# A change to a kernel

A Trainium2 kernel in raw Bass. Each change is traced through the code before it is run; then its result is given, and at the end why.

## The inputs

From the reference program:

~~~python
D_MODEL = 1024
BATCH = 1
SEQ = 256
DEPTH = 1
DEC_BATCH = 8
DEC_SEQ = 1
PAST_LEN = 2048
PAGE_SIZE = 128
CONV_CH = 384
CONV_WIDTH = 31
DIL_GROUPS = ((128, 1), (512, 4), (2048, 16))
DIL_HPG = 4
DIL_HEAD_DIM = 32
DIL_HEADS = 12
DIL_WIDTH = 384
MOBA_HEADS = 4
MOBA_HEAD_DIM = 64
MOBA_WIDTH = 256
MOBA_BLOCK = 256
MOBA_TOP_K = 3
MOBA_Q_CHUNK = 32
FF_HIDDEN = 4 * D_MODEL
N_BRANCH = 3
REL_BUCKETS = 32
REL_MAX_EXACT = 16
REL_MAX_DIST = 2048
N_ATT_HEADS = DIL_HEADS + MOBA_HEADS
NORM_EPS = 1e-6
IN_COLS = 2 * CONV_CH + 3 * DIL_WIDTH + 3 * MOBA_WIDTH + N_BRANCH * D_MODEL
kernel_name = 'gated_parallel_conv_dilated_moba_decoder_step'
F32 = jnp.float32
~~~

The reference program's inputs, by name, type and shape:

~~~text
x_prompt: float32 [1, 256, 1024]
x_sample: float32 [8, 1, 1024]
state_conv: float32 [1, 8, 30, 384]
state_dil_k0: float32 [1, 8, 128, 4, 32]
state_dil_v0: float32 [1, 8, 128, 4, 32]
state_dil_k1: float32 [1, 8, 512, 4, 32]
state_dil_v1: float32 [1, 8, 512, 4, 32]
state_dil_k2: float32 [1, 8, 2048, 4, 32]
state_dil_v2: float32 [1, 8, 2048, 4, 32]
cache_k: float32 [1, 160, 128, 4, 64]
cache_v: float32 [1, 160, 128, 4, 64]
page_table: int32 [8, 16]
rel_bias: float32 [32, 16]
norm_mix_g: float32 [1, 1024]
w_in: float32 [1, 1024, 5760]
b_gate: float32 [1, 3072]
conv_w: float32 [1, 31, 384]
conv_b: float32 [1, 384]
conv_ln_g: float32 [1, 384]
conv_ln_b: float32 [1, 384]
w_conv_out: float32 [1, 384, 1024]
dil_qn_g: float32 [1, 32]
dil_kn_g: float32 [1, 32]
w_dil_out: float32 [1, 128, 1024]
moba_qn_g: float32 [1, 64]
moba_kn_g: float32 [1, 64]
w_moba_out: float32 [1, 256, 1024]
w_out: float32 [1, 1024, 1024]
norm_ffn_g: float32 [1, 1024]
w_ff1: float32 [1, 1024, 4096]
w_ff2: float32 [1, 4096, 1024]
~~~

## The kernel

This version passes the check below. Parts that the changes do not touch are left out, as marked.

~~~python
from contextlib import ExitStack
import concourse.bass as bass
import numpy as np
from concourse import mybir
F32 = mybir.dt.float32
F32R = mybir.dt.float32r
I32 = mybir.dt.int32
U32 = mybir.dt.uint32
ALU = mybir.AluOpType
ACT = mybir.ActivationFunctionType
AX = mybir.AxisListType
P = 128
# ... lines 13 to 15 left out
T = SEQ + NS
C, KC, TAPS = 384, 3, 31
HALO = TAPS - 1
# ... lines 19 to 44 left out
for _k, _w in (("ident", P), ("eps", 1), ("sub8", 1), ("ones", P), ("sum32", DH), ("sum64", DH),
# ... lines 46 to 54 left out
for _k, _w in (("g_mix", KD), ("g_ffn", KD), ("b_gate", 3 * KD), ("conv_w", KC * TAPS), ("conv_b", KC),
               ("ln_g", KC), ("ln_b", KC), ("dqn", 1), ("dkn", 1), ("mqn", 1), ("mkn", 1)):
# ... lines 57 to 64 left out
def shape_constants():
# ... lines 66 to 71 left out
    put("ones", np.ones((P, P)))
# ... lines 73 to 105 left out
def build_layer(nc, A, O):
# ... lines 107 to 109 left out
    with ExitStack() as ctx:
# ... lines 111 to 120 left out
        def sem(name):
            return ctx.enter_context(nc.semaphore(name))
# ... lines 123 to 125 left out
        squ = sb("squ", [P, 2, T])
        idle = squ[:, 0, 0:P]
# ... lines 128 to 142 left out
        uext = sb("uext", [P, KC, HALO + SEQ])
        usx = sb("usx", [P, KC, NS, TAPS])
        ca = sb("ca", [P, KC, T])
        cb = sb("cb", [P, KC, T])
        csq = sb("csq", [P, KC, T], at=uext_at)
# ... lines 148 to 178 left out
        pnm = sb("pnm", [P, 2, NS])
        rnd = sb("rnd", [P, NG * NS, HPG])
        rnm = sb("rnm", [P, 2, NS, MH])
        ln = sb("ln", [P, 128])
        rt = sb("rt", [P, 32])
        r32 = sb("r32", [32, NB])
        top = sb("top", [32, 8])
        topi = sb("topi", [32, 8], U32)
        selb = sb("selb", [32, NB])
        selT = sb("selT", [NB, 32])
        mc = sb("mc", [P, 64])
        dg = sb("dg", [64, 64])
        lmax = sb("lmax", [P, 32])
        gmx = sb("gmx", [P, 64])
        ssum = sb("ssum", [P, 64])
        rden = sb("rden", [P, 64])
        t1 = sb("t1", [P, NG, 32])
        t2 = sb("t2", [P, 2, 32])
        nmax = sb("nmax", [P, 16])
        psum_ = sb("psum_", [P, 16])
        pinv = sb("pinv", [P, 16])
        xs = sb("xs", [P, 3, D], at=el_at)
        ssx = sb("ssx", [P, 8])
        mtmp = sb("mtmp", [P, 2, 3, T], at=el_at)
        place[0] = second_half
        hs = [sb(f"hs{k}", [P, KD, T], F32R) for k in range(2)]
        as_ = [sb(f"as{k}", [P, FT, T], F32R) for k in range(2)]
        ws = [[sb(f"ws{k}_{s}", [P, KD, P], F32R) for s in range(4)] for k in range(2)]
        rinv = sb("rinv", [P, T])
        rl = sb("rl", [P, 2, T])
        ra = sb("ra", [P, 2, T])
        yT = sb("yT", [P, 2, T])
        ynat = sb("ynat", [P, 3 * KD, P], at=acts_at)
        fraw = [sb(f"fraw{s}", [P, 2 * D], at=raw_at + s * 2 * D * 4) for s in range(4)]
        wo_raw = [raw[2], sb("wo1", [P, 3 * D], at=qkv_at), sb("wo2", [P, 2 * D], at=el_at + 2048 * 4)]
        wo_lo = [rawlo[2], sb("wolo1", [P, 3 * D], F32R, at=qkv_at), sb("wolo2", [P, 2 * D], F32R, at=el_at + 2048 * 4)]
        ps = ctx.enter_context(nc.psum_tensor("ps", [P, 8, 512], F32))
        def cst(name, rows=P):
            return const[0:rows, OFF[name][0]:OFF[name][1]]
        def par(name, k=0):
            return param[:, POFF[name][0] + k:POFF[name][0] + k + 1]
        ident, ones = cst("ident"), cst("ones")
        ps_l = ps[:, 4:8, :].rearrange("p a b -> p (a b)")
        first_in, const_in, page_in, hot_in, small_in, state_in = (sem(n) for n in (
            "first_in", "const_in", "page_in", "hot_in", "small_in", "state_in"))
        unit_in = [sem(f"unit_in{u}") for u in range(3)]
        x_in = [sem(f"x_in{t}") for t in range(3)]
        w_in = [sem(f"w_in{s}") for s in range(3)]
        wo_in = [sem(f"wo_in{s}") for s in range(2)]
        kv_in = [sem(f"kv_in{s}") for s in range(3)]
        e_in = [sem(f"e_in{s}") for s in range(2)]
        fw_in = [sem(f"fw_in{s}") for s in range(4)]
        rows_out, sk_in, sv_in = sem("rows_out"), sem("sk_in"), sem("sv_in")
        tab_clear, tab_in = sem("tab_clear"), sem("tab_in")
        stored, conv_stored, copied, y_stored = sem("stored"), sem("conv_stored"), sem("copied"), sem("y_stored")
        x_squared, x_std, x_scaled, h_turned, h_ready = (sem(n) for n in (
            "x_squared", "x_std", "x_scaled", "h_turned", "h_ready"))
        x_turned, x_out_dve, x_out_act, idle_clear = (sem(n) for n in ("x_turned", "x_out_dve", "x_out_act", "idle_clear"))
        rows_made, bias_made, bias_copied = sem("rows_made"), sem("bias_made"), sem("bias_copied")
        idx_ready = sem("idx_ready")
        whi_ready, wlo_ready, hin_hi, m_hi = sem("whi_ready"), sem("wlo_ready"), sem("hin_hi"), sem("m_hi")
        m_sum, inv_ready = sem("m_sum"), sem("inv_ready")
        z_done, z_evac = sem("z_done"), sem("z_evac")
        sq_ready, ms_done, std_done, qn_done = sem("sq_ready"), sem("ms_done"), sem("std_done"), sem("qn_done")
        rstd_done, expanded = sem("rstd_done"), sem("expanded")
        q2_clear, q2_hi, q_split, pick_ready = sem("q2_clear"), sem("q2_hi"), sem("q_split"), sem("pick_ready")
# ... lines 245 to 250 stand in the diff
        rows_placed, route_ready, route_dot, sel_ready, sel_turned, selT_ready, sel_spread, sel_read = (sem(n) for n in (
            "rows_placed", "route_ready", "route_dot", "sel_ready", "sel_turned", "selT_ready", "sel_spread", "sel_read"))
        mc_ready, mc_turned, dg_ready, max_spread, sub_ready, exp_done, sum_ready, den_dot, den_read = (
            sem(n) for n in ("mc_ready", "mc_turned", "dg_ready", "max_spread", "sub_ready", "exp_done",
                             "sum_ready", "den_dot", "den_read"))
        pvd_done, pvm_done, so_ready = sem("pvd_done"), sem("pvm_done"), sem("so_ready")
        vo_ready, vt_done, vod_ready, vd_turned, smz_clear = (sem(n) for n in (
            "vo_ready", "vt_done", "vod_ready", "vd_turned", "smz_clear"))
        mean_done, xc_ready, csq_ready, var_done, cstd, cy_ready, cyn, csg, cact_ready = (sem(n) for n in (
            "mean_done", "xc_ready", "csq_ready", "var_done", "cstd", "cy_ready", "cyn", "csg", "cact_ready"))
        score_done, l_read, l_ready, p_exp, p_ready, pt_done, pt_evac, o_done, o_evac = (sem(n) for n in (
            "score_done", "l_read", "l_ready", "p_exp", "p_ready", "pt_done", "pt_evac", "o_done", "o_evac"))
        gate_ready, br_done, br_read, m_ready = sem("gate_ready"), sem("br_done"), sem("br_read"), sem("m_ready")
        wo_done, x1_ready, x1_squared, x1_added, x1_summed, x1_std = (sem(n) for n in (
            "wo_done", "x1_ready", "x1_squared", "x1_added", "x1_summed", "x1_std"))
        h_hi, h_lo = sem("h_hi"), sem("h_lo")
        hi_ready, lo_ready, ff_done, bank_free = (sem(n) for n in (
            "hi_ready", "lo_ready", "ff_done", "bank_free"))
        ahi_ready, ra_ready, a_ready = sem("ahi_ready"), sem("ra_ready"), sem("a_ready")
        y_added, y_turned, y_evac = sem("y_added"), sem("y_turned"), sem("y_evac")
        w_in_v = A["w_in"].rearrange("l (k p) n -> p (l k) n", p=P)
        w_co = A["w_conv_out"].rearrange("l (k p) n -> p (l k) n", p=P)
        w_do = A["w_dil_out"].rearrange("l (k p) n -> p (l k) n", p=P)
        w_mo = A["w_moba_out"].rearrange("l (k p) n -> p (l k) n", p=P)
        w_o = A["w_out"].rearrange("l (k p) n -> p (l k) n", p=P)
        w1_v = A["w_ff1"].rearrange("l (k p) n -> p (l k) n", p=P)
        w2_v = A["w_ff2"].rearrange("l (k p) n -> p (l k) n", p=P)
        NCH = 20
        BR0, BR1, WO0 = 15, 16, 17
        parts = [0] + [1] * 15 + [2] + [1] * 3
        arrived = [16 * sum(parts[k] for k in range(c % 3, c + 1, 3)) for c in range(NCH)]
        def raw3(c, tiles=raw):
            return tiles[c % 3][:, :].rearrange("p (k n) -> p k n", n=C)
        def out_part(k, tiles):
            return tiles[k][:, :].rearrange("p (k n) -> p k n", n=min(C, D - k * C))
        def rawb(c):
            return raw[c % 3][:, :].rearrange("p (k n) -> p k n", n=D)
        NAT = ([("q", U_MQ + t, 384 + P * t) for t in range(2)] + [("k", U_MK + t, 384 + P * t) for t in range(2)]
               + [("v", U_MV + t, 384 + P * t) for t in range(2)] + [("q", U_DQ + t, P * t) for t in range(3)]
               + [("v", U_DV + t, P * t) for t in range(3)] + [("k", U_DK + t, P * t) for t in range(3)]
               + [("s", t, 0) for t in range(3)] + [("u", t, P * t) for t in range(3)])
        N_V, N_U = 10, 16
        IT_SK, IT_V, ITEMS = NS, NS + 1, 2 * NS + 1
        SLOT = [0, 1, 2, 0, 1, 2, 0, 1] + [2] + [0, 1, 0, 1, 0, 1, 1, 0]
        kv_parts = [1] * 8 + [3] + [1] * 8
        kv_arrived = [16 * sum(kv_parts[k] for k in range(s + 1) if SLOT[k] == SLOT[s]) for s in range(ITEMS)]
        SPREAD_BANK = [4, 4, 5, 5] * 2 + [6, 4, 5, 6, 4, 5, 6, 4]
        SPREAD_WAITS = [0] * 4 + [2, 2, 4, 4] + [0, 6, 8, 9, 10, 11, 12, 13]
        NAT_AT = {3.5: (0, 1), 10: (2, 3), 11: (4,), 12: (5,), 15: (6, 7), 17: (8,), 18: (9,), 19: (10, 11),
                  20: (12,), 21: (13, 14), 21.5: (15, 16), 22: (17,), 22.5: (18,), 23: (19,), 25: (20,)}
        SPREAD_AT = {4: (0, 1, 2, 3), 13: (4, 5), 17: (6, 7), 26: (8, 9, 10), 28: (11, 12, 13), 29: (14, 15)}
        NEW_AT, ROUTE_AT, TURN_SEL_AT, SPREAD_SEL_AT, TURN_MAX_AT, SPREAD_MAX_AT, EXPS_AT = 24, 27, 27.5, 28, 30.5, 31, 31.5
        PLACE_AT, WARM_EXP_AT, AFFINE_AT = 22, 26, 42.5
        SCORES_AT = {31.5: 0, 33: 1, 38: 2}
        EXP_AT = {32.5: 0, 33.5: 1, 39.5: 2}
        SCALE_AT = {33: 0, 35: 1, 40: 2}
        TURN_AT = {34.5: 0, 37: 1, 41: 2}
# ... lines 308 to 314 stand in the diff
                 41: 15, 43: 16}
        s_d, s_m = DH ** -0.5, ME ** -0.5
        state = [(A[f"state_dil_k{g}"], A[f"state_dil_v{g}"], O[f"dk{g}_s"], O[f"dv{g}_s"]) for g in range(3)]
        def raw_unit(u, low=False):
            if u < NU:
                part = raw3(u // 3, rawlo if low else raw)
            else:
                part = out_part((u - NU) // 3, wo_lo if low else wo_raw)
            return part[:, :, u % 3 * P:(u % 3 + 1) * P]
        def weights1(slot, u):
            return fraw[slot][:, :].rearrange("p (k n) -> p k n", n=2 * P)[:, :, u * P:(u + 1) * P]
        def weights2(slot, u):
            return fraw[slot][:, u * D:(u + 1) * D].rearrange("p (k n) -> p k n", n=P)
        block = ctx.enter_context(nc.Block())
        def spread_bank(n):
            half = n % 2 * MW if n < NS else 0
            return ps[:, SPREAD_BANK[n], half:half + (MW if n < NS else 384)]
        def group_probs(g):
            return smz[:, g].rearrange("p (n c) -> p n c", c=260)[:, :, 0:256].rearrange("p n (r c) -> p n r c", c=16)[:, :, :, 0:MH]
        def gate_tile(i):
            return gates[:, (i + 2 * KD) % (3 * KD)]
        def taps_at(c):
            return ps[:, 2, c * SEQ:(c + 1) * SEQ]
        def tap_buffer(k):
            return rx[:, 0:SEQ] if k % 3 == 2 else squ[:, k % 3, 0:SEQ]
        HEADS = [(0, 1, 2, 3), (0, 1), (2, 3)]
        PARTS = [2 * sum(len(x) for x in HEADS[:b]) for b in range(4)]
        SUB = [P, SEQ, SEQ]
        def rows_of(b, tile):
            return tile.rearrange("p (h c) -> p h c", c=4 * SUB[b])
        def sections(b):
            n, w = len(HEADS[b]), SUB[b]
            for k in range(2 * n):
                lo = k % n * 4 * w + k // n * 3 * w
                yield k, el[b % 2][:, lo:lo + (w if k >= n else 3 * w)]
        def square(q):
            return rx[:, :] if q % 3 == 2 else squ[:, q % 3]
        def expand_bank(q):
            return (7, 6, 7)[q - BATCHES[BATCH[q]][0]]
        def reversed_tiles(ap):
            return ap.rearrange("p (t c) -> p t c", c=P)[:, :, ::-1]
        def load_bias(eng, b):
            w = SUB[b]
            rows = el[b % 2][:, :].rearrange("p (h g c) -> p h g c", g=4, c=w)
            for k, h in enumerate(HEADS[b]):
                src = bass.AP(scratch.tensor, h * TW + SEQ - w, [[1, P], [HPG * TW, 4], [1, w]])
                eng.dma_start(rows[:, k], src).then_inc(e_in[b % 2], 16)
        @block.sync
        def _(sp):
            xp = A["x_prompt"].rearrange("b (t p) d -> p (b t) d", p=P)
            sp.dma_start(xnat[0:NS, 2, :], A["x_sample"].rearrange("b t d -> (b t) d")).then_inc(x_in[2], 16)
            for t in range(2):
                sp.dma_start(xnat[:, t], xp[:, t]).then_inc(x_in[t], 16)
            def load(c):
                if c >= 3:
                    last = c - 3
                    if last < 15:
                        sp.wait_ge(z_done, 3 * last + 3)
                    if c in (BR0, WO0):
                        sp.wait_ge(pvm_done, NS - 1)
                if c == 0:
                    for u in range(3):
                        k = CHUNK_ORDER[0] * C + u * P
                        sp.dma_start(raw_unit(u), w_in_v[:, :, k:k + P]).then_inc(unit_in[u], 16)
                elif c < 15:
                    k = CHUNK_ORDER[c]
# ... lines 381 to 493 left out
            with sp.Fori(1, 3) as i:
                load_and_store(i, True)
            load_and_store(3, False)
            for m in (6, 7):
                store_y(m)
            sp.wait_ge(y_stored, 16 * 2 * KD)
            sp.wait_ge(stored, 16 * 16)
            sp.wait_ge(conv_stored, 16 * 3)
            sp.wait_ge(copied, 16 * (4 * NS + 2))
        @block.gpsimd
        def _(pool):
            pool.dma_start(ptab[:, :], A["page_rows"]).then_inc(page_in, 16)
            pool.dma_start(const[:, NFIRST:], A["const"][:, NFIRST:]).then_inc(const_in, 16)
            pool.dma_start(tab[0:BUCKETS, :], A["rel_bias"]).then_inc(hot_in, 16)
            pool.dma_start(tab[BUCKETS:BUCKETS + 4, :], A["group"]).then_inc(hot_in, 16)
            pool.memset(tabm[:, :], 0.0).then_inc(tab_clear, 1)
            pool.wait_ge(tab_clear, 1)
            for a in range(4):
                pool.dma_start(tabm[a * BUCKETS:(a + 1) * BUCKETS, a * MH:(a + 1) * MH],
                               A["rel_bias"][:, NG * HPG:]).then_inc(tab_in, 16)
            for g in range(NG):
                pool.dma_start(tabm[g * BUCKETS:(g + 1) * BUCKETS, 4 * MH + g * HPG:4 * MH + (g + 1) * HPG],
                               A["rel_bias"][:, g * HPG:(g + 1) * HPG]).then_inc(tab_in, 16)
            pool.wait_ge(idx_ready, 1)
            pages = [A[k].rearrange("l n (c r) h e -> (l n c) (r h e)", r=ROWS) for k in ("cache_k", "cache_v")]
            def load_kv(s):
                n = s - IT_V
                if s == 2:
                    pool.wait_ge(x_turned, 5)
                    pool.wait_ge(x_scaled, 3)
                elif 3 <= s < NS:
                    pool.wait_ge(kred_done, s - 2)
                elif n in (0, 1):
                    pool.wait_ge(kred_done, 7 + n)
                elif n in (2, 3, 4, 5):
                    pool.wait_ge(pvm_done, n - 1)
                elif n == 6:
                    pool.wait_ge(pvm_done, 6)
                elif n == 7:
                    pool.wait_ge(pvd_done, 1)
                n = s if s < IT_SK else s - IT_V
                pool.indirect_dma_start(kv[SLOT[s]][:, :], None, pages[s >= IT_V],
                                        bass.IndirectOffsetOnAxis(ap=pidx[:, n:n + 1], axis=0)
                                        ).then_inc(kv_in[SLOT[s]], 16)
            def low(u):
                pool.wait_ge(whi_ready, u + 1)
                pool.tensor_tensor(raw_unit(u, True), raw_unit(u), whi[u % WR][:, :, :].bitcast(F32), ALU.subtract
                                   ).then_inc(wlo_ready, 1)
            def new_products():
                pool.wait_ge(z_evac, U_B)
                pool.wait_ge(qn_done, len(QK))
                pool.tensor_tensor(pnd[:, :, :], qkv[:, U_DQ:U_DQ + 3, SEQ:T], qkv[:, U_DK:U_DK + 3, SEQ:T], ALU.mult).then_inc(new_prod, 1)
                pool.tensor_tensor(pnm[:, :, :], qkv[:, U_MQ:U_MQ + 2, SEQ:T], qkv[:, U_MK:U_MK + 2, SEQ:T], ALU.mult).then_inc(new_prod, 1)
                pool.wait_ge(new_prod, 2)
                a = pnd[:, :, :].rearrange("p g n -> p (g n)").unsqueeze(2).broadcast_to([P, NG * NS, HPG])
                b = cst("hmask").unsqueeze(1).broadcast_to([P, NG * NS, HPG])
                pool.tensor_tensor(rnd[:, :, :], a, b, ALU.mult).then_inc(new_ready, 1)
                a = pnm[:, :, :].unsqueeze(3).broadcast_to([P, 2, NS, MH])
                b = cst("mmask").rearrange("p (t h) -> p t h", t=2).unsqueeze(2).broadcast_to([P, 2, NS, MH])
                pool.tensor_tensor(rnm[:, :, :, :], a, b, ALU.mult).then_inc(new_ready, 1)
            def gate_sample():
                pool.wait_ge(z_evac, U_G)
                pool.tensor_tensor(usx[:, :, :, HALO], ca[:, :, SEQ:T], cb[:, :, SEQ:T], ALU.mult).then_inc(u_ready, 1)
            def gate_prompt(c):
                pool.tensor_tensor(uext[:, c, HALO:], ca[:, c, 0:SEQ], cb[:, c, 0:SEQ], ALU.mult).then_inc(u_ready, 1)
            def add_tap(k):
# ... lines 560 to 565 stand in the diff
                    add_tap(k)
                if u == 0:
                    pool.dma_start(hot[:, :], A["hot"]).then_inc(hot_in, 16)
                    pool.memset(uext[:, :, 0:HALO], 0.0).then_inc(padded, 1)
                    pool.memset(sdp[:, NG * 32:], 0.0).then_inc(padded, 1)
# ... lines 571 to 576 stand in the diff
                if u == U_G + 3:
                    new_products()
                if u == U_G + 2:
                    gate_sample()
                    gate_prompt(0)
                if u == U_G + 3:
                    gate_prompt(1)
                    gate_prompt(2)
        @block.tensor
        def _(pe):
            def warm(bank, n):
                for _ in range(n):
                    pe.matmul(ps[:, bank, 0:P], idle, idle, start=True, stop=True)
            def turn_x():
                pe.wait_ge(first_in, 16)
                pe.wait_ge(x_in[2], 16)
                for i in range(KD):
                    ins = pe.transpose(ps[:, 4, i * NS:(i + 1) * NS], xnat[0:NS, 2, i * P:(i + 1) * P], ident[0:NS, 0:NS])
                ins.then_inc(x_turned, 1)
                for t in range(2):
                    pe.wait_ge(x_in[t], 16)
                    for i in range(KD):
                        at = i % 2 * SEQ + t * P
                        ins = pe.transpose(ps[:, i // 2, at:at + P], xnat[:, t, i * P:(i + 1) * P], ident)
                        if t and i % 2:
                            ins.then_inc(x_turned, 1)
            def turn_h(i):
                if i == 0:
                    pe.wait_ge(x_out_dve, 1)
                    pe.wait_ge(x_out_act, 1)
                    pe.wait_ge(x_scaled, 3)
                elif i == 4:
                    pe.wait_ge(x_out_act, 2)
                elif i == 5:
                    pe.wait_ge(x_out_dve, 3)
                elif i == 7:
                    pe.wait_ge(h_ready, 1)
                for t, n in ((2, NS), (0, P), (1, P)):
                    ins = pe.transpose(ps[:, H_BANK[i], t * P:t * P + n], xs[0:n, t, i * P:(i + 1) * P], ident[0:n, 0:n])
                ins.then_inc(h_turned, 1)
            def bias_tables():
                pe.wait_ge(const_in, 16)
                pe.wait_ge(hot_in, 48)
                pe.wait_ge(q_split, 2)
                pe.matmul(ps[0:16, 2, 0:TW], tab[:, :], hot[0:BUCKETS + 4, OH_TOE:OH_TOE + TW],
                          start=True, stop=True).then_inc(bias_made, 1)
                pe.wait_ge(tab_in, 16 * (4 + NG))
                for m in range(ROWS // 4):
                    pe.matmul(ps[:, 3, m * 16:(m + 1) * 16], hot[:, OH_MOBA + m * P:OH_MOBA + (m + 1) * P],
                              tabm[:, 0:4 * MH], start=True, stop=True)
                pe.matmul(ps[:, 3, 64:64 + NG * HPG], hot[0:NG * BUCKETS, OH_DIL:OH_DIL + P],
                          tabm[0:NG * BUCKETS, 4 * MH:], start=True, stop=True)
                pe.matmul(ps[:, 3, 76:92], ones[0:1, :], tab[0:1, :], start=True, stop=True).then_inc(bias_made, 1)
            def exact(out, u, ready, between=None):
                pe.wait_ge(whi_ready, u + 1)
                for k in range(KD):
                    if ready is not None:
                        pe.wait_ge(ready, k + 1)
                    for a in range(2):
                        pe.matmul(out, whi[u % WR][:, k], acts[a][:, k], start=k + a == 0, stop=False)
                if between is not None:
                    extras(between)
                pe.wait_ge(wlo_ready, u + 1)
                for k in range(KD):
                    ins = pe.matmul(out, raw_unit(u, True)[:, k], acts[0][:, k], start=False, stop=k == KD - 1)
                return ins
# ... lines 643 to 702 left out
                lo, hi = (384, 640) if n < NS else (0, 384)
                sel = pickq[:, n % NS:n % NS + 1].broadcast_to([2 * DH, P])
                pe.matmul(spread_bank(n), sel, q2[:, lo:hi], start=True, stop=True).then_inc(qb_done, 1)
            def new_logits():
                pe.wait_ge(new_ready, 2)
                pe.wait_ge(nat_evac, N_U - 1)
                pe.matmul(ps[:, 3, 256:352], ones, rnd[:, :, :].rearrange("p a b -> p (a b)"), start=True, stop=True)
                for t in range(2):
                    ins = pe.matmul(ps[:, 3, 352:384], ones, rnm[:, t].rearrange("p a b -> p (a b)"),
                                    start=t == 0, stop=t == 1)
                ins.then_inc(new_dot, 1)
            def route():
                pe.wait_ge(route_ready, 1)
                pe.wait_ge(new_read, 4)
                pe.matmul(ps[0:32, 3, 384:392], rt[:, :], cst("blk"), start=True, stop=True).then_inc(route_dot, 1)
            def turn_selection():
                pe.wait_ge(sel_ready, 1)
                pe.transpose(ps[0:NB, 3, 392:424], selb[:, :], ident[0:32, 0:32]).then_inc(sel_turned, 1)
            def spread_selection():
                pe.wait_ge(selT_ready, 1)
                pe.matmul(ps[:, 3, 424:456], cst("blkT", NB), selT[:, :], start=True, stop=True).then_inc(sel_spread, 1)
            def turn_max():
                pe.wait_ge(sel_read, 1)
                pe.wait_ge(mc_ready, 2)
                pe.transpose(ps[0:64, 3, 256:384], mc[:, :], ident).then_inc(mc_turned, 1)
            def spread_max():
                pe.wait_ge(dg_ready, 1)
                pe.matmul(ps[:, 3, 384:448], ones[0:64, :], dg[:, :], start=True, stop=True).then_inc(max_spread, 1)
            def denominators():
                pe.wait_ge(sum_ready, 2)
                pe.wait_ge(cstd, 1)
                pe.matmul(ps[:, 2, 0:64], ones, ssum[:, :], start=True, stop=True).then_inc(den_dot, 1)
            def values_dilated():
                pe.wait_ge(sv_in, 16 * NG)
                pe.wait_ge(padded, 2)
                pe.wait_ge(l_read, 3)
                for half in range(2):
                    for g in range(NG):
                        for j in range(4):
                            n = 4 * half + j
                            ins = pe.matmul(ps[j * DH:(j + 1) * DH, 5, half * P:(half + 1) * P],
                                            sdp[:, g * 32 + 4 * n:g * 32 + 4 * n + DH], stv[:, g, n],
                                            start=g == 0, stop=g == NG - 1, tile_position=(0, j * DH))
                ins.then_inc(pvd_done, 1)
            def turn_dilated():
                pe.wait_ge(pt_evac, 12)
                for half in range(2):
                    ins = pe.matmul(ps[:, 6, 16 * half:16 * half + 16], vod[:, half * P:(half + 1) * P], cst("pick16"),
                                    start=True, stop=True)
                ins.then_inc(vd_turned, 1)
            def values_moba(n):
                it = IT_V + n
                if n == 0:
                    pe.wait_ge(exp_done, 4)
                elif n == 4:
                    pe.wait_ge(vo_ready, 1)
                pe.wait_ge(kv_in[SLOT[it]], kv_arrived[it])
                vv = kv[SLOT[it]][:, :].rearrange("p (r c) -> p r c", c=MW)
                for r in range(ROWS):
                    j, at = r % 4, n % 4 * 256 + 16 * r
                    ins = pe.matmul(ps[j * DH:j * DH + 16, 3, 256:512], smz[:, n // 4, at:at + 16], vv[:, r],
                                    start=n % 4 == 0 and r < 4, stop=n % 4 == 3 and r >= ROWS - 4, tile_position=(0, j * DH))
                ins.then_inc(pvm_done, 1)
            def turn_sums(g):
                pe.wait_ge(vo_ready, g + 1)
                for half in range(2):
                    at = half * 32 + 16 * g
# ... lines 770 to 786 stand in the diff
                    pe.wait_ge(conv_done, 1)
                    pe.wait_ge(qn_done, len(QK))
                elif b == 1:
                    pe.wait_ge(l_read, 1)
                else:
                    pe.wait_ge(pt_evac, 8)
                w, qs = SUB[b], slice(P if b else 0, SEQ if b else P)
                out = ps_l.rearrange("p (h g c) -> p h g c", g=4, c=w)
                for g in range(NG):
                    for k, h in enumerate(HEADS[b]):
                        r = slice(h * DH, (h + 1) * DH)
                        pe.matmul(out[:, k, g], qkv[r, U_DQ + g, qs], qkv[r, U_DK + g, 0:w], start=True, stop=True)
                for k, h in enumerate(HEADS[b]):
                    r = slice(h % 2 * ME, (h % 2 + 1) * ME)
                    ins = pe.matmul(out[:, k, 3], qkv[r, U_MQ + h // 2, qs], qkv[r, U_MK + h // 2, 0:w], start=True, stop=True)
                ins.then_inc(score_done, 1)
            def turn_probs(b):
                pe.wait_ge(p_ready, PARTS[b + 1])
                if b == 1:
                    pe.wait_ge(o_evac, 1)
                elif b == 0:
                    pe.wait_ge(l_read, 2)
                else:
                    pe.wait_ge(vod_ready, 1)
                for c in range(16):
                    ins = pe.transpose(ps[:, 4 + c // 4, c % 4 * P:(c % 4 + 1) * P], el[b % 2][:, c * P:(c + 1) * P], ident)
                    if c % 4 == 3:
                        ins.then_inc(pt_done, 1)
            def values_prompt(t):
                pe.wait_ge(pt_evac, 12 if t else 4)
                def turned(h, g, k):
                    b = 1 + h // 2 if t else 0
                    c = (h % 2 * 8 + 2 * g if t else 4 * h + g) + k
                    return el[b % 2][:, c * P:(c + 1) * P]
                steps = [(g, k) for g in range(NG) for k in range(t + 1)]
                for i, (g, k) in enumerate(steps):
                    for h in range(HPG):
                        pe.matmul(ps[h * DH:(h + 1) * DH, 4, 0:P], vnat[:, k, g * P + h * DH:g * P + (h + 1) * DH],
                                  turned(h, g, k), start=i == 0, stop=i == len(steps) - 1, tile_position=(0, h * DH))
                for pair in range(2):
                    for k in range(t + 1):
                        for e in range(2):
                            h = 2 * pair + e
                            ins = pe.matmul(ps[e * ME:(e + 1) * ME, 4, (1 + pair) * P:(2 + pair) * P],
                                            vnat[:, k, 384 + h * ME:384 + (h + 1) * ME], turned(h, 3, k),
                                            start=k == 0, stop=k == t, tile_position=(0, e * ME))
                ins.then_inc(o_done, 1)
            def branches(i):
                if i == 0:
                    pe.wait_ge(so_ready, 2)
                    pe.wait_ge(o_evac, 2)
                    pe.wait_ge(z_evac, NU)
                    pe.wait_ge(w_in[BR1 % 3], arrived[BR1])
                if i >= 2:
                    pe.wait_ge(br_read, i - 1)
                b0 = 3 * (i % 2)
                cols = slice(i * P, (i + 1) * P)
                pe.matmul(ps[:, b0, 0:T], rawb(BR1)[:, 0, cols], oT[:, 0], start=True, stop=True)
                for t in range(2):
                    pe.matmul(ps[:, b0 + 1, 0:T], rawb(BR1)[:, 1 + t, cols], oT[:, 1 + t], start=t == 0, stop=t == 1)
                if i == 0:
                    pe.wait_ge(cact_ready, 1)
                    pe.wait_ge(w_in[BR0 % 3], arrived[BR0])
                for t in range(KC):
                    ins = pe.matmul(ps[:, b0 + 2, 0:T], rawb(BR0)[:, t, cols], ca[:, t], start=t == 0, stop=t == KC - 1)
                ins.then_inc(br_done, 1)
            def project_out(i):
# ... lines 854 to 856 left out
            def sum_x1():
                pe.wait_ge(x1_added, KD - 2)
                pe.matmul(ps[:, 0, 0:T], ones, rx[:, :], start=True, stop=False)
                pe.wait_ge(x1_squared, KD)
                pe.matmul(ps[:, 0, 0:T], ones, squ[:, (KD - 1) % 2], start=False, stop=True).then_inc(x1_summed, 1)
# ... lines 862 to 869 left out
            def extras(at):
# ... lines 871 to 908 left out
                if at == MEAN_CONV_AT:
                    conv_mean()
                if at == VAR_CONV_AT:
                    conv_var()
                if at == DEN_AT:
# ... lines 914 to 963 left out
        def _(sc):
# ... lines 965 to 1009 left out
            def take(j):
# ... lines 1011 to 1035 left out
                elif j < U_G:
                    sc.copy(ca[:, j - U_A], z).then_inc(z_evac, 1)
# ... lines 1038 to 1067 left out
            def place_rows():
                sc.wait_ge(qn_done, len(QK))
                sc.copy(ps[:, 7, 0:64], bias[:, 0:64])
                sc.copy(ps[:, 7, 64:64 + KC * TAPS], param[:, POFF["conv_w"][0]:POFF["conv_w"][1]]).then_inc(rows_placed, 1)
# ... lines 1072 to 1087 left out
            def conv_square():
                sc.wait_ge(xc_ready, KC)
                sc.activation(csq[:, :, :], cb[:, :, :], ACT.Square).then_inc(csq_ready, 1)
            def conv_deviation():
                sc.wait_ge(var_done, 1)
                sc.activation(rx[:, :], ps[:, 2, 0:T], ACT.Sqrt, bias=cst("eps"), scale=1.0 / C).then_inc(cstd, 1)
            def conv_affine():
                sc.wait_ge(cy_ready, 1)
                for t in range(KC):
                    sc.activation(ca[:, t], cb[:, t], ACT.Identity, bias=par("ln_b", t), scale=par("ln_g", t)
                                  ).then_inc(cyn, 1)
                sc.wait_ge(cyn, KC)
                sc.activation(csq[:, :, :], ca[:, :, :], ACT.Sigmoid).then_inc(csg, 1)
            def tap(k):
                w = param[:, POFF["conv_w"][0] + 2 * TAPS + k:POFF["conv_w"][0] + 2 * TAPS + k + 1]
                src = uext[:, 2, k:k + SEQ]
                if k == 0:
                    sc.wait_ge(u_ready, KC + 1)
                    sc.wait_ge(padded, 1)
                    sc.activation(ca[:, 2, 0:SEQ], src, ACT.Identity, bias=par("conv_b", 2), scale=w).then_inc(conv_step[2], 1)
                    return
                if k >= 4:
                    sc.wait_ge(conv_step[2], k - 2)
# ... lines 1111 to 1130 left out
            for j in range(NU):
# ... lines 1132 to 1138 left out
                for at in (j, j + 0.5):
# ... lines 1140 to 1163 left out
                    if at == MEAN_CONV_AT:
                        conv_square()
                    if at == VAR_CONV_AT:
# ... lines 1167 to 1192 left out
            for i in range(KD):
# ... lines 1194 to 1197 left out
                else:
                    if i >= 3:
                        sc.wait_ge(x1_added, i - 2)
                    sc.activation(squ[:, i % 2], xT[:, i], ACT.Square).then_inc(x1_squared, 1)
# ... lines 1202 to 1242 left out
        def _(v):
# ... lines 1244 to 1253 left out
            v.tensor_scalar(pidx[:, :], ptab[:, :], float(PAGE // ROWS), cst("sub8"), ALU.mult, ALU.add
# ... lines 1255 to 1293 left out
            def sum_heads(n):
                v.wait_ge(prod_done, n + 1)
                v.tensor_reduce(sm[:, n], kv[SLOT[n]][:, :].rearrange("p (a e) -> p a e", e=ME), AX.X, ALU.add
                                ).then_inc(kred_done, 1)
            def score_state(lo, hi):
# ... lines 1299 to 1304 left out
                if hi == NS:
                    v.wait_ge(prod_done, 2 * NS)
                    v.tensor_reduce(ps[:, 5, 0:96], stk[:, :, :, :].rearrange("p g n (h e) -> p (g n h) e", e=DH), AX.X,
                                    ALU.add).then_inc(kred_done, 1)
            def taps(lo, hi):
                w = param[:, POFF["conv_w"][0]:POFF["conv_w"][1]].rearrange("p (c k) -> p c k", c=KC)
                for k in range(lo, hi):
                    for c in range(2):
                        src, acc = uext[:, c, k:k + SEQ], taps_at(c)
                        if k == 0:
                            v.wait_ge(u_ready, KC + 1)
                            v.wait_ge(padded, 1)
                            v.wait_ge(nat_evac, N_U)
                            v.tensor_scalar(acc, src, w[:, c, 0:1], par("conv_b", c), ALU.mult, ALU.add
                                            ).then_inc(conv_step[c], 1)
                        else:
                            v.wait_ge(conv_step[c], k)
                            v.scalar_tensor_tensor(ca[:, c, 0:SEQ] if k == TAPS - 1 else acc, src, w[:, c, k:k + 1], acc,
                                                   ALU.mult, ALU.add).then_inc(conv_step[c], 1)
            def sample_taps():
# ... lines 1325 to 1327 left out
                w = ps[:, 7, 64:64 + KC * TAPS].rearrange("p (c k) -> p c k", c=KC)
                for c in range(KC):
                    step(v.tensor_tensor(usx[:, c], usx[:, c], w[:, c:c + 1, :].broadcast_to([P, NS, TAPS]), ALU.mult))
                taken = ps[:, 7, 160:160 + KC * NS].rearrange("p (c n) -> p c n", c=KC)
                step(v.tensor_reduce(taken, usx[:, :, :, :], AX.X, ALU.add))
                b = param[:, POFF["conv_b"][0]:POFF["conv_b"][1]].unsqueeze(2).broadcast_to([P, KC, NS])
                v.tensor_tensor(ca[:, :, SEQ:T], taken, b, ALU.add).then_inc(conv_done, 1)
# ... lines 1335 to 1338 left out
            def new_rows():
                v.wait_ge(new_dot, 1)
                v.wait_ge(bias_copied, 2)
                for g in range(4):
                    cols = slice(g * 32, g * 32 + 32)
                    v.scalar_tensor_tensor(nh(ln[:, cols]), nh(ps[:, 3, 256 + g * 32:288 + g * 32]), s_d if g < NG else s_m,
                                           rows_n(76 + 4 * g, 4), ALU.mult, ALU.add).then_inc(new_read, 1)
            def route_sums():
                v.wait_ge(kred_done, NS)
                v.tensor_reduce(rt[:, :].rearrange("p (n h) -> p n h", h=MH),
                                sm[:, :, :].rearrange("p n (r h) -> p n h r", h=MH), AX.X, ALU.add).then_inc(route_ready, 1)
                v.wait_ge(route_ready, 1)
                v.wait_ge(rows_placed, 1)
                step(v.scalar_tensor_tensor(sm[:, :, :], sm[:, :, :], s_m,
                                            ps[:, 7, 0:64].unsqueeze(1).broadcast_to([P, NS, 64]), ALU.mult, ALU.add))
            def state_logits():
                v.wait_ge(kred_done, NS + 1)
                for g in range(NG):
                    cols = slice(g * 32, g * 32 + 32)
                    ins = v.scalar_tensor_tensor(nh(sd[:, cols]), nh(ps[:, 5, cols]), s_d, rows_n(64 + 4 * g, 4),
                                                 ALU.mult, ALU.add)
# ... lines 1360 to 1363 left out
            def select_blocks():
# ... lines 1365 to 1372 left out
                step(v.tensor_reduce(some, same.rearrange("p (k b) -> p b k", b=NB), AX.X, ALU.add))
                v.tensor_scalar(selb[:, :], some, -NEG, NEG, ALU.mult, ALU.add).then_inc(sel_ready, 1)
# ... lines 1375 to 1377 left out
            def cache_maxima():
# ... lines 1379 to 1381 left out
                v.tensor_tensor(m4, m4, mask, ALU.add).then_inc(sel_read, 1)
# ... lines 1383 to 1404 left out
            def sample_sums():
                v.wait_ge(exp_done, 4)
                v.tensor_reduce(ssum[:, 0:32], sd.rearrange("p (g m) -> p m g", g=NG), AX.X, ALU.add
                                ).then_inc(sum_ready, 1)
                for g in range(2):
                    ins = v.tensor_reduce(nh(ssum[:, 32 + 16 * g:48 + 16 * g]), group_probs(g).rearrange("p n r h -> p n h r"),
                                          AX.X, ALU.add)
                ins.then_inc(sum_ready, 1)
                step(v.tensor_reduce(lmax[:, :], ln[:, 0:96].rearrange("p (g m) -> p m g", g=NG), AX.X, ALU.add))
            def sample_denominators():
                v.wait_ge(den_dot, 1)
                v.tensor_tensor(gmx[:, 0:32], ps[:, 2, 0:32], lmax[:, :], ALU.add)
                v.tensor_tensor(gmx[:, 32:64], ps[:, 2, 32:64], ln[:, 96:128], ALU.add).then_inc(den_read, 1)
                v.wait_ge(den_read, 1)
                step(v.reciprocal(rden[:, :], gmx[:, :]))
            def outputs_dilated():
# ... lines 1421 to 1424 left out
                step(v.tensor_reduce(lmax[:, :], t1[:, :, :].rearrange("p g m -> p m g"), AX.X, ALU.add))
                step(v.tensor_tensor(lmax[:, :], lmax[:, :], ps[:, 6, 0:32], ALU.add))
# ... lines 1427 to 1429 left out
                v.tensor_reduce(oT[:, 0, SEQ:T], nh(lmax[:, :]), AX.X, ALU.add).then_inc(so_ready, 1)
            def outputs_moba():
# ... lines 1432 to 1436 left out
                step(v.tensor_tensor(t2[:, :, :], t2[:, :, :], ps[:, 3, 0:64].rearrange("p (t m) -> p t m", t=2), ALU.add))
# ... lines 1438 to 1440 left out
                v.tensor_reduce(oT[:, 1:3, SEQ:T], t2v, AX.X, ALU.add).then_inc(so_ready, 1)
            def conv_center():
                v.wait_ge(conv_step[2], TAPS)
                v.wait_ge(mean_done, 1)
                for t in range(KC):
                    v.scalar_tensor_tensor(cb[:, t], ps[:, 2, 0:T], -1.0 / C, ca[:, t], ALU.mult, ALU.add
                                           ).then_inc(xc_ready, 1)
            def conv_scale():
                v.wait_ge(cstd, 1)
                step(v.reciprocal(rx[:, :], rx[:, :]))
                v.tensor_tensor(cb[:, :, :], cb[:, :, :], rx[:, :].unsqueeze(1).broadcast_to([P, KC, T]), ALU.mult
                                ).then_inc(cy_ready, 1)
            def conv_swish():
                v.wait_ge(csg, 1)
                v.tensor_tensor(ca[:, :, :], ca[:, :, :], csq[:, :, :], ALU.mult).then_inc(cact_ready, 1)
            def prompt_logits(b):
# ... lines 1457 to 1460 left out
                v.scalar_tensor_tensor(e[:, :, 0:3 * w], z[:, :, 0:3 * w], s_d, e[:, :, 0:3 * w], ALU.mult, ALU.add)
                v.scalar_tensor_tensor(e[:, :, 3 * w:], z[:, :, 3 * w:], s_m, e[:, :, 3 * w:], ALU.mult, ALU.add
# ... lines 1463 to 1528 left out
            taps(28, TAPS)
# ... lines 1530 to 1536 left out
            def merge(i):
# ... lines 1538 to 1546 left out
                step(v.tensor_tensor(mt[:, 0], mt[:, 0], mt[:, 1], ALU.add))
                v.tensor_tensor(mt[:, 0], mt[:, 0], mt[:, 2], ALU.add).then_inc(m_sum, 1)
# ... lines 1549 to 1566 left out
            for i in range(KD):
                v.wait_ge(wo_done, i + 1)
                v.tensor_tensor(xT[:, i], xT[:, i], ps[:, 6 + i % 2, 0:T], ALU.add).then_inc(x1_ready, 1)
                if i:
                    low_x1(i - 1)
                if i >= 2:
# ... lines 1573 to 1575 left out
                    v.tensor_tensor(rx[:, :], rx[:, :], squ[:, (i - 1) % 2], ALU.add).then_inc(x1_added, 1)
# ... lines 1577 to 1604 left out
            def add_residual(i, m):
                v.wait_ge(ff_done, i * 8 + 4 * m + 40)
                v.tensor_tensor(yT[:, m:m + 1], xT[:, bass.ds(i * 2 + m, 1)], ps[:, 4 + m:5 + m, 0:T], ALU.add
# ... lines 1608 to 1625 left out
def kernel(**inputs):
# ... lines 1627 to 1632 left out
    a["param"] = np.concatenate(
        [cols(inputs["norm_mix_g"], KD), cols(inputs["norm_ffn_g"], KD), cols(inputs["b_gate"], 3 * KD),
         np.asarray(inputs["conv_w"])[0].reshape(TAPS, KC, P).transpose(2, 1, 0).reshape(P, KC * TAPS),
         cols(inputs["conv_b"], KC), cols(inputs["conv_ln_g"], KC), cols(inputs["conv_ln_b"], KC)]
# ... lines 1637 to 1649 left out
~~~

## The check

Each version is built for the chip and then run in the instruction-level simulator with its race detector on. The run must end, and the outputs must be finite and agree with the reference within bounds. A version can fail by a data race, a semaphore race, a deadlock, NaN or inf, wrong values, a read of memory that it has not written, or a refusal by the build. The simulator fills memory that was never written with NaN and refuses most reads of bytes that still belong to an earlier tile.

## Change 1, to the kernel above

~~~diff
--- before.py
+++ after.py
@@ -245,6 +245,7 @@
         nat_done, nat_evac = sem("nat_done"), sem("nat_evac")
         qb_done, prod_done, kred_done = sem("qb_done"), sem("prod_done"), sem("kred_done")
         padded, u_ready, conv_done, tap_ready = sem("padded"), sem("u_ready"), sem("conv_done"), sem("tap_ready")
+        conv_summed = sem("conv_summed")
         conv_step = [sem(f"conv_step{c}") for c in range(KC)]
         dve = sem("dve_step")
         new_prod, new_ready, new_dot, new_read = sem("new_prod"), sem("new_ready"), sem("new_dot"), sem("new_read")
@@ -308,7 +309,8 @@
         VALUES_AT = {35.5: 0, 42: 1}
         SUM_AT = {32.5: 0, 33.5: 1, 35: 2, 36.5: 3, 37.5: 4, 39: 5, 42.5: 6, 43: 7}
         DIL_AT, TURN_DIL_AT, TURN_SUM_AT = 40.5, 42, 44
-        MEAN_CONV_AT, VAR_CONV_AT, DEN_AT = 39.5, 41.5, 43.5
+        MEAN_CONV_AT, VAR_CONV_AT, DEN_AT = 40, 41.5, 43.5
+        MEAN_SUM_AT, VAR_SUM_AT = 40, 41
         TAP_AT = {23 + k / 2: k for k in range(TAPS)}
         ADD_AT = {26 + k: tuple(x for x in (2 * k, 2 * k + 1) if 0 < x < TAPS) for k in range((TAPS + 1) // 2)}
         KV_AT = {2: 0, 3: 1, 5: 2, 10: 3, 13: 4, 16: 5, 18: 6, 21: 7, 25: 9, 28: 10, 35: 11, 36: 12, 37: 13, 38: 14,
@@ -560,6 +562,10 @@
                 pool.wait_ge(tap_ready, k)
                 pool.wait_ge(conv_step[2], k)
                 pool.tensor_tensor(ca[:, 2, 0:SEQ], ca[:, 2, 0:SEQ], tap_buffer(k), ALU.add).then_inc(conv_step[2], 1)
+            def conv_sum(k, tiles):
+                pool.tensor_tensor(squ[:, k], tiles[:, 0], tiles[:, 1], ALU.add).then_inc(conv_summed, 1)
+                pool.wait_ge(conv_summed, 2 * k + 1)
+                pool.tensor_tensor(squ[:, k], squ[:, k], tiles[:, 2], ALU.add).then_inc(conv_summed, 1)
             for u in range(NU + KD):
                 low(u)
                 for k in ADD_AT.get(u, ()):
@@ -571,6 +577,14 @@
                     pool.memset(q2[:, :].bitcast(F32), 0.0).then_inc(q2_clear, 1)
                 if u in KV_AT:
                     load_kv(KV_AT[u])
+                if u == MEAN_SUM_AT:
+                    pool.wait_ge(conv_done, 1)
+                    for c in range(KC):
+                        pool.wait_ge(conv_step[c], TAPS)
+                    conv_sum(0, ca)
+                if u == VAR_SUM_AT:
+                    pool.wait_ge(csq_ready, 1)
+                    conv_sum(1, csq)
                 if u == 32:
                     pool.wait_ge(qb_done, 2 * NS)
                     pool.memset(smz[:, :, :], 0.0).then_inc(smz_clear, 1)
@@ -770,17 +784,11 @@
                     ins = pe.matmul(ps[:, 3, at:at + 16], vo[:, half * P:(half + 1) * P], cst("pick4"), start=True, stop=True)
                 ins.then_inc(vt_done, 1)
             def conv_mean():
-                pe.wait_ge(conv_done, 1)
-                for c in range(KC):
-                    pe.wait_ge(conv_step[c], TAPS)
-                for t in range(KC):
-                    ins = pe.matmul(ps[:, 2, 0:T], ones, ca[:, t], start=t == 0, stop=t == KC - 1)
-                ins.then_inc(mean_done, 1)
+                pe.wait_ge(conv_summed, 2)
+                pe.matmul(ps[:, 2, 0:T], ones, squ[:, 0], start=True, stop=True).then_inc(mean_done, 1)
             def conv_var():
-                pe.wait_ge(csq_ready, 1)
-                for t in range(KC):
-                    ins = pe.matmul(ps[:, 2, 0:T], ones, csq[:, t], start=t == 0, stop=t == KC - 1)
-                ins.then_inc(var_done, 1)
+                pe.wait_ge(conv_summed, 4)
+                pe.matmul(ps[:, 2, 0:T], ones, squ[:, 1], start=True, stop=True).then_inc(var_done, 1)
             def scores(b):
                 if b == 0:
                     pe.wait_ge(mc_ready, 2)
~~~

### Trace

1. The diff, hunk by hunk.
 - Semaphores: adds `conv_summed`.
 - Schedule: `MEAN_CONV_AT` goes from 39.5 to 40, and `MEAN_SUM_AT, VAR_SUM_AT = 40, 41` is new.
 - Pool helper: `conv_sum(k, tiles)` issues two `tensor_tensor` adds into `squ[:, k]`, each adding 1 to `conv_summed`.
 - Pool loop: at u == 40 it waits on `conv_done` and `conv_step[0..2]`, then runs `conv_sum(0, ca)`. At u == 41 it waits on `csq_ready`, then runs `conv_sum(1, csq)`.
 - PE: `conv_mean` and `conv_var` each drop to one matmul into `ps[:, 2, 0:T]` from `squ[:, 0]` or `squ[:, 1]`, waiting on `conv_summed` 2 and 4. The waits on `conv_done`, `conv_step` and `csq_ready` leave `conv_mean` and `conv_var`.

2. Legality of the new operands. `squ` is `[P, 2, T]`, and `ca` and `csq` are `[P, KC, T]`, so `squ[:, k]`, `tiles[:, 0]`, `tiles[:, 1]` and `tiles[:, 2]` are all [128, T]. All of them are SBUF, made by `sb(...)`. The Trainium skill's PSUM page bars GpSimd from PSUM, and no operand of `conv_sum` is there. The PE reads `squ[:, 0]` as moving operand and writes one PSUM bank. These closures hold for shape and memory.

3. Counts on `conv_summed`. `conv_sum(0)`: the first add takes it to 1, the wait is for `2*0+1 = 1`, the second add takes it to 2. `conv_sum(1)`: the first add takes it to 3, the wait is for `2*1+1 = 3`, the second takes it to 4. Can an increment from `conv_sum(1)` stand in for the second of `conv_sum(0)` at the PE's wait for 2? `conv_sum(1)` follows `csq_ready`, which follows `sc.wait_ge(xc_ready, KC)`. `conv_center` increments that after `v.wait_ge(mean_done, 1)`, and `mean_done` follows the PE's wait for 2. The increments are therefore ordered. The wait between the two adds also orders the read of `squ[:, k]` after its write.

4. Who else uses `squ`? `tap_buffer(k)` returns `squ[:, k % 3, 0:SEQ]` for k % 3 of 0 or 1. The pool reads those in `add_tap(k)`. The last use of slot 0 is k = 30 (30 % 3 = 0), and the last of slot 1 is k = 28. `conv_sum(0)` overwrites slot 0, so it must follow `add_tap(30)`. Its guard is `conv_step[c] >= TAPS` with TAPS = 31, for c = 0, 1, 2. That guard protects the bytes provided that it can be met where it stands.

5. Can `conv_step[0]` and `conv_step[1]` reach 31? In `taps(lo, hi)` on the vector engine, k = 0 adds one and each of k = 1 to 30 adds one, which makes 31. The last call shown is `taps(28, TAPS)`. Its place relative to the projection units is in left-out lines, so nothing is concluded about these two.

6. Can `conv_step[2]` reach 31 when the pool asks for it? The increments printed are these:
 - `tap(0)` on the scalar engine: `sc.activation(ca[:, 2, 0:SEQ], ... ).then_inc(conv_step[2], 1)`, value 1.
 - `add_tap(k)` on the pool: `pool.wait_ge(conv_step[2], k)`, then an add with `.then_inc(conv_step[2], 1)`, value k + 1.
 The rest of the scalar's `tap(k)` is left out. Its printed reuse wait is `sc.wait_ge(conv_step[2], k - 2)` for k >= 4. With a three-buffer ring, tap k needs add k - 3 complete, and that add leaves k - 2, so the wait fits exactly one increment per add. `add_tap(k)` separately waits `tap_ready` for k, which is the scalar's signal for the later taps. The value 31 therefore comes only from `add_tap(30)`.

7. Where is `add_tap(30)` issued? `ADD_AT = {26 + k: tuple(x for x in (2 * k, 2 * k + 1) if 0 < x < TAPS) for k in range((TAPS + 1) // 2)}`, with range(16).
 - k = 0: u = 26, taps (1,), since 0 is excluded.
 - k = 1: u = 27, taps (2, 3).
 - k = 7: u = 33, taps (14, 15).
 - k = 14: u = 40, taps (28, 29).
 - k = 15: u = 41, taps (30,), since 31 is excluded.
 So `add_tap(30)` belongs to pool iteration u = 41.

8. The pool iteration at u = 40, in program order. `low(40)` waits for `whi_ready` 41 and issues. `add_tap(28)` takes `conv_step[2]` to 29, and `add_tap(29)` takes it to 30. The later `if u == MEAN_SUM_AT` branch waits for `conv_done` 1, then for `conv_step[0]`, `conv_step[1]` and `conv_step[2]` to be at least 31. The third stands at 30. The only missing increment is that of `add_tap(30)`, which follows on the same pool queue after `low(41)`. A wait on a sequencer holds everything behind it on that engine, so the increment is never issued.

9. Could the old placement contradict this count? There the PE, not the pool, waited for 31, at 39.5. The pool was free to go on to u = 41 and issue `add_tap(30)`, provided that `whi_ready` ran ahead of the PE by enough units, as a ring `whi[u % WR]` allows. Moving the wait onto the pool's own queue makes it depend on a later instruction of itself. Moving the PE's position to 40 has no effect on that.

10. Could another engine release it? Does the scalar engine's `tap(30)`, at `TAP_AT` 23 + 15 = 38, raise `conv_step[2]`? If every later scalar tap raised it too, the waits `k` in `add_tap` and `k - 2` in `tap` would no longer protect the accumulator and the ring. The printed protocol therefore leaves no other source, and step 6 stands.

11. Remaining places.
 - Bank 2: `taps_at` reads and writes by the vector engine would be ordered before `conv_mean` through the pool's waits on `conv_step` and then `conv_summed`. The vector engine's read in `conv_center` precedes `csq_ready`, hence `conv_var`.
 - `csq`: the sigmoid overwrites it only after `cyn`, `cy_ready`, `cstd`, `var_done` and `conv_summed` 4, so the pool's reads are finished.
 - `squ` in the x1 phase: the squares on the scalar engine come in the output projection, and `branches(0)` waits for `cact_ready`, which follows `var_done`, so the PE has read both slots.
 - Range: the input has 5760 columns, or 45 units, so u = 40 and 41 are both reached.
 - `idle` is `squ[:, 0, 0:P]`. The later calls of `warm` are left out, and nothing is concluded about them.

12. Weighing. Values, counts on `conv_summed` and buffer lifetimes close. The pool's wait for `conv_step[2]` 31 at u = 40 precedes the sole increment to 31, at u = 41, on the same queue. This does not depend on timing. The PE then stops at `conv_summed` 2, which also holds up `mean_done` and everything after it. The forecast is a hang.

Verdict before the run: it deadlocks (chance of passing: 3 in 100).

### Result

The version deadlocked.

~~~text
DeadlockException: Deadlock detected!
simulate(): machine quiescent with 15 timeline(s) still parked — deadlock:
  Core 0: PL waits for an instruction of its own.
  The program has branches, so an instruction said to be still to come may never run.
  Core 0: PL is stuck at I-732 (TensorTensor, kernel.py:566): conv_step2 (Sem178) is 30 and must be >= 31. PL I-739 (TensorTensor, kernel.py:564) would add 1, but comes 4 instructions after this wait, on the same engine.
  Core 0: DVE is stuck at I-4889 (EventSemaphore, just before kernel.py:1454): conv_step2 (Sem178) is 30 and must be >= 31. PL I-739 (TensorTensor, kernel.py:564) would add 1, but comes 4 instructions after I-732, where PL is stuck.
  Core 0: SP 
~~~

## Trying a fix

Steps 6 to 8 found it: PL I-732 wants conv_step2 at 31, it stands at 30, and I-739 at kernel.py:564 follows behind. The line `MEAN_SUM_AT, VAR_SUM_AT = 40, 41` sets this off; the sum must follow `add_tap(30)`, so moving its unit to 41 suffices and keeps the guard.

~~~diff
--- before.py
+++ after.py
@@ -311,5 +311,5 @@
         DIL_AT, TURN_DIL_AT, TURN_SUM_AT = 40.5, 42, 44
         MEAN_CONV_AT, VAR_CONV_AT, DEN_AT = 40, 41.5, 43.5
-        MEAN_SUM_AT, VAR_SUM_AT = 40, 41
+        MEAN_SUM_AT, VAR_SUM_AT = 41, 41
         TAP_AT = {23 + k / 2: k for k in range(TAPS)}
         ADD_AT = {26 + k: tuple(x for x in (2 * k, 2 * k + 1) if 0 < x < TAPS) for k in range((TAPS + 1) // 2)}
~~~

At u = 41 `add_tap(30)` now precedes the guard, so 31 can be reached. The original already needed `low(41)` while the PE stood at 39.5, so `whi_ready` 42 should come. The new risk is that both sums share u = 41: the pool waits for `csq_ready` before `low(42)`. The conv steps at 40 should need no later pool unit. Left-out schedules and uses of `idle` could still hide a cycle or race. Chance of passing: 85 in 100.

The patched version passed the check.

The run confirms that the guard for 31 can be met at u = 41 and that both sums can share that unit; the patched version was not run on a chip. The patch cures the fault and keeps every wait and both sums. The wait for `csq_ready` before `low(42)` is no new risk of the patch: change 1 already had it, with `VAR_SUM_AT` at 41. What the patch alters is that the first sum and its waits now come after `low(41)` and `add_tap(30)`. The schedules that the try left open are not printed, so for them the run is the evidence.

## Why change 1 failed

The deciding rule follows from the code and the message: one engine's stream cannot pass its own unmet wait. Before the change the wait for `TAPS` stood in `conv_mean` on the PE, so the pool was free to go on to its last add. A chip could not meet this wait either; the Trainium skill's page on debugging hangs names unsatisfiable semaphore waits as a cause of hangs.

The trace in hindsight. The forecast of a hang was right. Step 8 decided it, resting on the expansion of `ADD_AT` in step 7, and both hold against the message.

Step 6 inferred from the printed waits that the left-out part of scalar `tap(k)` adds nothing after k = 0; the value at which the semaphore stood and the source that the message names bear this out. Step 5 left the place of `taps(28, TAPS)` open; the patched version ends, so the vector taps are issued in time. Step 9 leaned on the unprinted `WR`; the patched run agrees with it, since the pool gets past `low(41)`. Step 11 left `warm` on `idle` open; the failing run does not test it, and the patched version passed the race detector.

To carry over. When a wait is moved onto the engine that produces part of what it waits for, expand the schedule tables and check that each of the engine's own increments that the wait needs is issued before the wait.
